# A change to a kernel

A Trainium2 kernel in raw Bass. Each change is traced through the code before it is run; then its result is given, and at the end why.

## The inputs

From the reference program:

~~~python
D_MODEL = 1024
BATCH = 1
SEQ = 512
DEPTH = 2
DEC_BATCH = 8
DEC_SEQ = 1
PAST_LEN = 256
PAGE_SIZE = 128
HEAD_DIM = 64
A_WIDTH = D_MODEL // 2
A_HEADS = A_WIDTH // HEAD_DIM
A_KV_HEADS = A_HEADS // 4
KV_WIDTH = A_KV_HEADS * HEAD_DIM
CMP_BLOCK = 32
CMP_STRIDE = CMP_BLOCK // 2
SEL_BLOCK = 64
SEL_TOP = 16
WINDOW = 512
FORCE_SCORE = 1.0e4
ROT_DIM = HEAD_DIM // 4
ROPE_THETA = 500000.0
B_WIDTH = D_MODEL // 4
CONV_W = 31
C_WIDTH = D_MODEL // 4
C_HEADS = C_WIDTH // HEAD_DIM
LORA_W = 32
LORA_A = 32
LORA_G = 64
RW_SPLITS = (C_WIDTH, C_WIDTH, C_WIDTH, LORA_W, LORA_A, LORA_G)
RW_COLS = sum(RW_SPLITS)
IN_SPLITS = (A_WIDTH,) + (KV_WIDTH,) * 6 + (3 * A_HEADS, B_WIDTH, B_WIDTH, RW_COLS)
IN_COLS = sum(IN_SPLITS)
D_FF = 11 * D_MODEL // 4
RMS_EPS = 1e-6
LN_EPS = 1e-5
GN_EPS = 64e-5
kernel_name = 'nsa_conv_rwkv7_hybrid_step'
~~~

The reference program's inputs, by name, type and shape:

~~~text
x_prompt: float32 [1, 512, 1024]
x_sample: float32 [8, 1, 1024]
cache_cmp_k: float32 [2, 20, 128, 2, 64]
cache_cmp_v: float32 [2, 20, 128, 2, 64]
cache_sel_k: float32 [2, 20, 128, 2, 64]
cache_sel_v: float32 [2, 20, 128, 2, 64]
cache_win_k: float32 [2, 8, 256, 2, 64]
cache_win_v: float32 [2, 8, 256, 2, 64]
state_conv: float32 [2, 8, 30, 256]
state_shift: float32 [2, 8, 896]
state_wkv: float32 [2, 8, 4, 64, 64]
page_table: int32 [8, 2]
w_in: float32 [2, 1024, 2712]
w_out: float32 [2, 1024, 1024]
norms: float32 [2, 6, 1024]
grp_norm: float32 [2, 1024]
ffn_gate: float32 [2, 2, 1024, 2816]
ffn_up: float32 [2, 2, 1024, 2816]
ffn_down: float32 [2, 2, 2816, 1024]
cmp_pe: float32 [2, 2, 32, 64]
cmp_w: float32 [2, 2, 2048, 64]
conv_w: float32 [2, 31, 256]
conv_b: float32 [2, 256]
conv_ln_g: float32 [2, 256]
conv_ln_b: float32 [2, 256]
conv_pw: float32 [2, 256, 256]
conv_pw_b: float32 [2, 256]
rw_mu: float32 [2, 896]
rw_w0: float32 [2, 256]
rw_w2: float32 [2, 32, 256]
rw_a0: float32 [2, 256]
rw_a2: float32 [2, 32, 256]
rw_g2: float32 [2, 64, 256]
rw_kk: float32 [2, 256]
rw_ka: float32 [2, 256]
rw_rk: float32 [2, 4, 64]
rw_ln_w: float32 [2, 256]
rw_ln_b: float32 [2, 256]
~~~

## The kernel

This version passes the check below. Parts that the changes do not touch are left out, as marked.

~~~python
from contextlib import ExitStack
import concourse.bass as bass
from concourse import mybir
import numpy as np
F32 = mybir.dt.float32
F32R = mybir.dt.float32r
I32 = mybir.dt.int32
ALU = mybir.AluOpType
ACT = mybir.ActivationFunctionType
X = mybir.AxisListType.X
P = 128
DEPTH, D, SEQ, DEC = 2, 1024, 512, 8
TOK = SEQ + DEC
HALF = TOK // 2
KC = D // P
DFF = 2816
FC = DFF // P
HD = 64
NQ, NKV = 8, 2
QT = SEQ // P
PAST, PAGE = 256, 128
NPAGE = PAST // PAGE
# ... lines 23 to 29 left out
CH = 64
# ... lines 31 to 36 left out
SCALE = HD ** -0.5
RMS_EPS, LN_EPS, GN_EPS = 1e-6, 1e-5, 64e-5
C_ID, C_ONES, C_BONES, C_ROT, C_CAUS, C_CMPM, C_DMASK, C_LVL, C_LT1, C_STR, C_INC, C_I2, C_COS, C_SIN, C_EPS, C_END = (
# ... lines 40 to 54 left out
    end = np.arange(NCMP) * CS + CB - 1
# ... lines 56 to 82 left out
V_GRP, V_CB, V_CLG, V_CLB, V_PWB, V_MU, V_W0, V_A0, V_KK, V_KA, V_RK, V_LW, V_LB = (
# ... lines 84 to 87 left out
U_UP = (0, 100)
U_DN = (44, 144)
U_IN, U_OUT, U_END = 68, 90, 168
KE = 6
# ... lines 92 to 100 stand in the diff
    "act_stage act_step ah_ready akv_mm akv_out bonus_in bonus_mm bonus_used cg_sig cmean cmp_out const_in "
    "conv_in conv_state_out conv_state_t croot csq cvar de_ready decayed dm_ready do_ready dp_ready dpt_out "
# ... lines 103 to 110 stand in the diff
    "wu_out wu_out_d wwin_in x_cos x_dec_out x_in x_ready x_rows_out x_t xc_a xc_d xc_p xc_t xh_ready xl_ready "
    "y_masked y_mm y_out y_st y_t z_ready z_used zb_ready "
).split()
PER = {
    "act_step": 18, "akv_mm": 2, "akv_out": 2, "bonus_mm": 1, "bonus_used": 1, "cg_sig": 1, "cmean": 1, "cmp_out": 2,
    "conv_in": 32, "conv_state_out": 1, "conv_state_t": 1, "croot": 2, "csq": 2, "cvar": 2, "de_ready": 3,
    "decayed": 2, "dm_ready": 3, "do_ready": 3, "dp_ready": 3, "dpt_out": 3, "dpt_ready": 3, "ds_ready": 3,
# ... lines 118 to 124 stand in the diff
    "st_ready": 16, "stack_out": 8, "stack_t": 8, "state_st": 80, "state_t": 1, "svpage_in": 256, "swk_ready": 2,
    "swk_t": 2, "tap": 62, "trans_mm": 2, "u_ready": 1, "unit_done": 168, "vc_t": 1, "vec_in": 256, "vec_t": 1,
    "vpage_in": 256, "wc_in": 64, "win_ready": 2, "wkv_st": 64, "wu_mm": 2, "wu_out": 1, "wu_out_d": 1, "wwin_in": 64,
    "x_cos": 6, "x_ready": 12, "xc_a": 2, "xc_d": 2, "xc_p": 4, "xc_t": 2, "y_masked": 12, "y_mm": 12, "z_ready": 5,
# ... lines 129 to 136 left out
    def at(self, name):
        return self.n.get(name, 0)
def trunk(nc, a, o):
    es = ExitStack()
    with es:
# ... lines 142 to 144 left out
        def S(name):
            return sems[name]
        reached = {}
        lay = [0]
        def at(name, n):
            return n + PER[name] * lay[0]
        def stage(name):
            group = next(g for g, names in MILESTONES.items() if name in names)
            return S(group), MILESTONES[group].index(name) + 1 + lay[0] * len(MILESTONES[group])
        def reach(name):
            sem, n = stage(name)
            group = next(g for g, names in MILESTONES.items() if name in names)
            n -= lay[0] * len(MILESTONES[group])
            assert reached.get(group, 0) == n - 1, f"{name} is out of order"
            reached[group] = n
            return sem
        fence = es.enter_context(nc.semaphore("fence"))
        ps = es.enter_context(nc.psum_tensor("ps", [P, 8, 512], F32))
# ... lines 163 to 172 left out
        merged = over("merged", at_x, 0, [P, KC, TOK])
# ... lines 174 to 181 left out
        big = over("big", at_a, 0, [P, FC * TOK])
# ... lines 183 to 189 left out
        cst = sb("cst", [P, C_END])
        vec = sb("vec", [P, 104])
        vn = sb("vn", [P, DEPTH * 6 * KC])
        sq = sb("sq", [P, 2, TOK])
        rstd = sb("rstd", [P, TOK])
        cr = sb("cr", [P, TOK])
        sg = sb("sg", [P, 2, TOK])
        pages = sb("pages", [1, DEC * NPAGE], I32)
# ... lines 198 to 201 left out
        ident = cst[:, C_ID:C_ID + P]
        ones = cst[:, C_ONES:C_ONES + P]
# ... lines 204 to 209 left out
            def link(ins):
                ins.then_inc(S(name), 1)
                eng.wait_ge(S(name), at(name, tally.up(name)))
# ... lines 213 to 311 left out
        def act_root(act, name, h):
            act.activation(rstd[:, half(h)], ps[:, 6 + h, 0:HALF], ACT.Sqrt, scale=1.0 / D,
                           bias=cst[:, C_EPS:C_EPS + 1]).then_inc(S(name), 1)
# ... lines 315 to 399 left out
        def sp_slot(sp, u, j=None):
            if u + U_END * lay[0] >= 4 or j is not None:
                sp.wait_ge(S("unit_done"), count(u - 3, j))
                if j is not None:
                    sp.sem_inc(fence, 1)
        def sp_unit(sp, u, src, nk=UK, j=None):
# ... lines 406 to 413 left out
        def act_unit(act, u, nk=UK, j=None):
            act.wait_ge(S(f"nat_full{slot(u)}"), landed(u, j))
            act.activation(wH[:, slot(u), 0:nk, :], nat[:, slot(u), 0:nk, :], ACT.Copy).then_inc(S("hi_ready"), 1)
# ... lines 417 to 443 left out
        def sp_ffn(sp, l, f):
            L = slice(l, l + 1)
# ... lines 446 to 467 left out
        def act_ffn(act, f):
            def chunk(c, j=None):
# ... lines 470 to 473 left out
                act.activation(sg[:, c, :], sg[:, c, :], ACT.Silu).then_inc(S("sg_ready"), 1)
                act.wait_ge(S("gm_ready"), chunks(f, c + 1, j))
                dst = actH[:, c:c + 1, :] if j is None else actH[:, bass.ds(j * 2 + c, 1), :]
                act.activation(dst, sg[:, c:c + 1, :], ACT.Copy).then_inc(S("ah_ready"), 1)
# ... lines 478 to 482 left out
        def dve_ffn(dve, f):
            def chunk(c, j=None):
# ... lines 485 to 499 left out
                dve.tensor_tensor(lo, sg[:, c:c + 1, :], hi.bitcast(F32), ALU.subtract).then_inc(S("gu_used"), 1)
# ... lines 501 to 517 left out
        def dve_out(dve, e, f, link=None):
# ... lines 519 to 533 left out
        def act_out(act, e, f):
            units = [u for u, *_ in dn_units(f)]
            for m in range(KC):
# ... lines 537 to 544 left out
                act.activation(halves(f_v[:, m, :]), pair(2 * (m % 2)), ACT.Copy).then_inc(S("f_out"), 1)
                act.activation(halves(sq[:, m % 2, :]), pair(2 * (m % 2)), ACT.Square).then_inc(S("fq_ready"), 1)
            act_end(act, e)
        xin = big[:, 0:QT * D].rearrange("p (i n) -> p i n", n=D)
        xin_d = big[0:DEC, QT * D:(QT + 1) * D]
        vst = sb("vst", [P, 2, P])
        vn_in = sq[0:DEPTH * 6 * KC, 0, 0:P]
        def sp_first(sp):
# ... lines 553 to 566 stand in the diff
            for c in range(KC):
                b = 2 * (c % 2)
                if c >= 2:
                    pe.wait_ge(S("x_rows_out"), c - 1)
                    pe.wait_ge(S("x_dec_out"), c - 1)
                for i in range(QT):
                    pe.transpose(ps[:, b, i * P:(i + 1) * P], xin[:, i, c * P:(c + 1) * P], ident)
                pe.transpose(ps[:, b + 1, 0:DEC], xin_d[:, c * P:(c + 1) * P], ident[0:DEC, 0:DEC]).then_inc(S("x_t"), 1)
            pe.wait_ge(S("x_rows_out"), KC)
            pe.wait_ge(S("x_dec_out"), KC)
        def act_first(act, c):
            act.wait_ge(S("x_t"), c + 1)
            act.activation(hT[:, c, 0:SEQ], ps[:, 2 * (c % 2), :], ACT.Copy).then_inc(S("x_rows_out"), 1)
        def dve_first(dve):
# ... lines 581 to 586 left out
            for c in range(KC):
                dve.wait_ge(S("x_t"), c + 1)
                dve.tensor_copy(hT[:, c, SEQ:TOK], ps[:, 2 * (c % 2) + 1, 0:DEC]).then_inc(S("x_dec_out"), 1)
        def sp_vectors(sp, l):
            L = slice(l, l + 1)
# ... lines 592 to 599 stand in the diff
                sp.dma_start(vst[V_GRP:V_GRP + 4, 0, g * HD:(g + 1) * HD],
                               a["grp_norm"][L, g * 256:(g + 1) * 256].rearrange("a (t d) -> (a t) d", d=HD))\
                    .then_inc(S("vec_in"), 16)
            put(V_GRP + 4, 4, a["grp_norm"][L, 512:1024].rearrange("a (c p) -> (a c) p", p=P))
# ... lines 604 to 609 left out
        def pe_vectors(pe):
            pe.wait_ge(S("vec_in"), at("vec_in", 16 * 16))
            pe.transpose(ps[:, 4, 0:V_END], vst[0:V_END, 0, :], ident[0:V_END, 0:V_END])
# ... lines 613 to 630 left out
        def act_last(act):
            for i in range(QT + 1):
                m = P if i < QT else DEC
                for n in range(2):
                    act.wait_ge(S("y_t"), 2 * i + n + 1)
                    act.activation(big[0:m, i * D + n * 512:i * D + (n + 1) * 512], ps[0:m, 2 * (i % 2) + n, :],
                                   ACT.Copy).then_inc(S("y_out"), 1)
        def sp_last(sp):
            for i in range(QT):
                sp.wait_ge(S("y_out"), 2 * i + 2)
                sp.dma_start(o["y_prompt"][0, i * P:(i + 1) * P, :], big[:, i * D:(i + 1) * D]).then_inc(S("y_st"), 16)
            sp.wait_ge(S("y_out"), 2 * QT + 2)
            sp.dma_start(o["y_sample"].rearrange("b t n -> (b t) n"), big[0:DEC, QT * D:(QT + 1) * D])\
                .then_inc(S("y_st"), 16)
            sp.wait_ge(S("y_st"), 16 * (QT + 1))
# ... lines 646 to 657 left out
        small = wks[:, 5632:6536]
        gates = wks[:, 6536:6656].rearrange("p (i n) -> p i n", n=3 * NQ)
# ... lines 660 to 677 left out
        def sp_project(sp, T, l):
            L = slice(l, l + 1)
# ... lines 680 to 698 left out
            for v in range(2):
                for g in range(2):
                    sp.dma_start(peN[:, v, g * HD:(g + 1) * HD], a["cmp_pe"][L, v].rearrange("a j d -> (a j) d"))\
                        .then_inc(S("pe_in"), 16)
# ... lines 703 to 705 left out
        def pe_project(pe, T):
            for c in range(4, NPROJ):
                if c == 5:
                    pe_conv_state_in(pe)
                pe.wait_ge(S("p_used"), at("p_used", c - 1 if c >= 6 else c - 3))
# ... lines 711 to 728 left out
        def pe_conv_state_in(pe):
            pe.wait_ge(S("conv_in"), at("conv_in", 32))
            pe.wait_ge(S("p_used"), at("p_used", 3))
# ... lines 732 to 736 left out
        def pe_turn(pe, first, last):
            for n in range(first, last):
                b = 6 if n < 2 else 2 * (n % 2)
                if n == 0:
                    pe.wait_ge(S("p_used"), at("p_used", 10))
                if n == 1:
                    pe.wait_ge(S("rot_used"), at("rot_used", 1))
                if n == 2:
                    pe.wait_ge(S("p_used"), at("p_used", NPROJ - 1))
                if n == 3:
                    pe.wait_ge(S("p_used"), at("p_used", NPROJ))
# ... lines 748 to 751 left out
        def pe_rows(pe, first, last):
            for i in range(first, last):
                m = P if i < QT else DEC
                b = 4 + 2 * (i % 2)
                if i == 0:
                    pe.wait_ge(S("p_used"), at("p_used", T_VW + 1))
# ... lines 758 to 811 left out
        def dve_rope(dve, T, link, first, last):
            for n in range(first, last):
# ... lines 814 to 819 left out
                dst = proj[:, t, :] if n < 2 else qrT[:, n - 2, :]
# ... lines 821 to 834 left out
        def sp_rows_out(sp, T, l):
            L = slice(l, l + 1)
            names = ("cmp_k", "cmp_v", "sel_k", "sel_v", "win_k", "win_v")
            sp.wait_ge(S("r_used"), at("r_used", 2 * (QT + 1)))
            for n, name in enumerate(names):
                sp.dma_start(o[f"p_{name}"][L].rearrange("a b (i p) g d -> p (a b i) (g d)", p=P),
                             rows[:, 0:QT, n * P:(n + 1) * P]).then_inc(S("rows_st"), 16)
                if n < 4:
                    dst = o[f"s_{name}"][L].rearrange("a b t g d -> (a b t) (g d)")
                else:
                    dst = o[f"s_{name}"][L, :, PAST - 1].rearrange("a b g d -> (a b) (g d)")
                    src = a[f"cache_{name}"][L, :, 1:PAST].rearrange("a b t g d -> (a b) (t g d)")
# ... lines 847 to 872 left out
        def dve_conv_end(dve, T, link):
# ... lines 874 to 881 left out
            dve.sem_inc(reach("conv_ready"), 1)
        def pe_conv_state(pe, T):
            pe.wait_ge(S("u_ready"), at("u_ready", 1))
            pe.wait_ge(S("r_used"), at("r_used", 2 * (QT + 1)))
# ... lines 886 to 892 left out
            pe.wait_ge(S("pe_in"), at("pe_in", 64))
# ... lines 894 to 900 left out
        def act_conv_state(act, T, link):
# ... lines 902 to 908 left out
            act.sem_inc(reach("state_rows"), 1)
        def sp_state_out(sp, T, l):
            L = slice(l, l + 1)
            sp.wait_ge(*stage("state_rows"))
            for dst, src in ((o["p_conv"][L].rearrange("a b j n -> (a b j) n"), cout[0:CW - 1, 0:256]),
# ... lines 914 to 918 left out
                sp.dma_start(dst, src).then_inc(S("state_st"), 16)
        def dve_conv_centre(dve, T, link):
            dve.wait_ge(S("cmean"), at("cmean", 1))
# ... lines 922 to 925 left out
            dve.sem_inc(reach("c_centered"), 1)
        def dve_conv_scale(dve, T, link):
# ... lines 928 to 933 left out
            dve.sem_inc(reach("c_scaled"), 1)
        def dve_conv_bias(dve, T, link):
# ... lines 936 to 940 left out
            dve.sem_inc(reach("ob_ready"), 1)
        def dve_conv_merge(dve, T, link):
# ... lines 943 to 949 left out
            dve.sem_inc(reach("conv_done"), 1)
        def act_conv_square(act, T, link):
            act.wait_ge(*stage("c_centered"))
            link(act.activation(sg[:, :, :], cT[:, :, :], ACT.Square))
            act.sem_inc(S("csq"), 1)
        def act_conv_root(act, T):
            act.wait_ge(S("cvar"), at("cvar", 1))
            act.activation(halves(cr[:, :]), pair(4), ACT.Sqrt, scale=1 / 256,
                           bias=cst[:, C_EPS + 1:C_EPS + 2]).then_inc(S("croot"), 1)
        def act_conv_silu(act, T, link):
            act.wait_ge(*stage("c_scaled"))
# ... lines 961 to 963 left out
            act.sem_inc(reach("c_act"), 1)
        def act_conv_sum(act, T, link):
            act.wait_ge(*stage("ob_ready"))
            link(act.activation(sg[:, :, :], cT[:, :, :], ACT.Square))
            act.sem_inc(S("csq"), 1)
        def act_conv_sum_root(act, T, link):
            act.wait_ge(S("cvar"), at("cvar", 2))
            act.activation(halves(cr[:, :]), pair(2), ACT.Sqrt, scale=1 / 256,
                           bias=cst[:, C_EPS:C_EPS + 1]).then_inc(S("croot"), 1)
        def pe_conv_mean(pe, T):
            pe.wait_ge(*stage("conv_ready"))
# ... lines 975 to 977 left out
            ins.then_inc(S("cmean"), 1)
# ... lines 979 to 983 left out
        def pe_conv_pw(pe, T):
            pe.wait_ge(S("pw_in"), at("pw_in", 16))
            pe.wait_ge(*stage("c_act"))
            pe.wait_ge(S("r_used"), at("r_used", 2 * (QT + 1)))
# ... lines 988 to 999 left out
        PT = wks[:, 2592:4640].rearrange("p (s g n) -> p s g n", s=2, g=2)
# ... lines 1001 to 1007 left out
        oacc = big[:, 0:QT * 512].rearrange("p (i n) -> p i n", n=512)
        kT = [proj[:, t, :] for t in (T_KS, T_KW)]
        qT = proj[:, T_Q:T_Q + 4, :]
        otmp = big[:, 3100:3612]
        page_k = big[:, 4096:6144].rearrange("p (x n) -> p x n", n=P)
# ... lines 1013 to 1017 left out
        wvd = mix[:, T_Q * TOK:T_Q * TOK + 2048].rearrange("p (x n) -> p x n", n=P)
        dP = small[0:64, 0:264]
        dPT = small[:, 264:456].rearrange("p (n m) -> p n m", n=3)
# ... lines 1021 to 1028 stand in the diff
        oD = small[:, 584:616].rearrange("p (t b) -> p t b", t=4)
        oD2 = small[:, 616:648].rearrange("p (t b) -> p t b", t=4)
        peT = wks[:, 4968:4968 + 2 * CB].rearrange("p (v j) -> p v j", v=2)
        peN = small[0:CB, 648:904].rearrange("p (v n) -> p v n", v=2)
        def sp_pages(sp, l, names, dsts, sem_name):
            for x in range(DEC * NPAGE):
                pg = sp.value_load(pages[0:1, x:x + 1], min_val=0, max_val=a[f"cache_{names[0]}"].shape[1] - 1)
                for name, dst in zip(names, dsts):
                    sp.dma_start(dst[:, x, :], a[f"cache_{name}"][slice(l, l + 1), bass.ds(pg, 1)]
                                 .rearrange("a b t g d -> t (a b) (g d)").squeeze(1)).then_inc(S(sem_name), 16)
        def sp_compress_w(sp, T, l, v):
            if v == 0:
                sp.wait_ge(*stage("wc_zero"))
# ... lines 1042 to 1046 left out
        def pool_compress_zero(pool, T, link):
            pool.wait_ge(S("unit_done"), at("unit_done", U_IN))
            link(pool.memset(big[:, 0:CB * P], 0.0))
            pool.sem_inc(reach("wc_zero"), 1)
        def by_phase(v):
            return v.rearrange("p (n s) -> p s n", s=CS)
        def pool_compress(pool, T, link):
            pool.wait_ge(S("unit_done"), at("unit_done", U_IN + NPROJ))
            for v in range(2):
                if v:
                    pool.wait_ge(S("win_ready"), at("win_ready", v))
                pool.tensor_copy(xc[:, :, 0:SEQ // CS], by_phase(proj[:, T_KC + v, 0:SEQ])).then_inc(S("xc_p"), 1)
                if v == 0:
                    pool.wait_ge(*stage("state_rows"))
                pool.tensor_copy(xc[:, :, XCOLS // CS:NB], by_phase(peT[:, v, :])).then_inc(S("xc_p"), 1)
        XB = (0, 1, 6, 7)
        def pe_compress_t(pe, T, v):
            if v == 0:
                pe.wait_ge(S("kpage_in"), at("kpage_in", DEC * NPAGE * 16))
                pe.wait_ge(*stage("state_rows"))
# ... lines 1067 to 1074 left out
        def pe_compress(pe, T, v):
            pe.wait_ge(S("wc_in"), at("wc_in", 32 * (v + 1)))
            pe.wait_ge(*stage("ob_ready"))
# ... lines 1078 to 1100 left out
        def dve_compress(dve, T, link, v):
# ... lines 1102 to 1104 left out
            dve.sem_inc(S("cmp_out"), 1)
        VB = (4, 5, 0)
        def pe_cmp_rows(pe, T):
            pe.wait_ge(S("cmp_out"), at("cmp_out", 2))
            pe.transpose(ps[0:NCMP, VB[0], 0:P], vcmp[:, 0:NCMP], ident)
            for b in range(DEC):
                o_ = P + b * P
# ... lines 1112 to 1114 left out
        def dve_cmp_rows(dve, T, link):
# ... lines 1116 to 1120 left out
            dve.sem_inc(reach("vc_ready"), 1)
            dve.wait_ge(*stage("gates_ready"))
        def act_gates(act, T, link):
            act.wait_ge(S("r_used"), at("r_used", 2 * (QT + 1)))
            act.activation(gates[:, 0:QT, :], rows[:, 0:QT, 768:792], ACT.Sigmoid)
            link(act.activation(gates[0:DEC, QT, :], rows[0:DEC, QT, 768:792], ACT.Sigmoid))
            act.sem_inc(reach("gates_ready"), 1)
# ... lines 1128 to 1130 left out
        def width_of(i, br):
            return P if br == CMPB else (128, 256, 512, 512)[i]
        UNITS = [(i, br, t) for i in range(QT) for br in range(3) for t in range(0, 4, 512 // width_of(i, br))]
        DONE = [max(n for n, v in enumerate(UNITS) if v[:2] == (k // 3, k % 3)) + 1 for k in range(3 * QT)]
        def heads_of(u):
            i, br, t0 = UNITS[u]
            w = width_of(i, br)
            return [(t0 + x, g, x * w) for x in range(512 // w) for g in range(2)]
        def pe_scores(pe, u):
# ... lines 1140 to 1142 left out
            if u >= 2:
                pe.wait_ge(S("p_exp"), at("p_exp", u - 1))
# ... lines 1145 to 1151 left out
        def pe_prompt(pe, T):
            pe.wait_ge(*stage("vc_ready"))
# ... lines 1154 to 1156 left out
            for u, (i, br, t0) in enumerate(UNITS):
                nk, nt, kk = keys_of(i, br)
                pe.wait_ge(S("p_exp"), at("p_exp", u + 1))
                if u:
                    pe.wait_ge(S("pt_a"), at("pt_a", u))
                    pe.wait_ge(S("pt_d"), at("pt_d", u))
                for t, g, c in heads_of(u):
                    for n in range(nt):
                        ins = pe.transpose(ps[0:kk, 4 + g, c + n * P:c + (n + 1) * P],
                                           prob[:, u % 2, g, c + n * P:c + n * P + kk], ident)
                ins.then_inc(S("pt_ready"), 1)
                if u + 2 < len(UNITS):
# ... lines 1169 to 1190 stand in the diff
            nk = keys_of(i, br)[0]
            act.wait_ge(S("nm_ready"), at("nm_ready", u + 1))
            if u >= 2:
                act.wait_ge(S("pt_ready"), at("pt_ready", u - 1))
            for t, g, c in heads_of(u):
                off = (i * 3 + br) * 8 + 2 * t + g
                n = 8 * (u % 2) + (g * 512 + c) // width_of(i, br)
                ins = act.activation(prob[:, u % 2, g, c:c + nk], ps[:, 2 * (u % 2) + g, c:c + nk], ACT.Exp,
                                     scale=SCALE, bias=negm[:, n:n + 1], accum_out=ssum[:, off:off + 1])
            ins.then_inc(S("p_exp"), 1)
        def turned(v, u):
            i, br, _ = UNITS[u]
            return v.rearrange("p (x w) -> p x w", w=width_of(i, br))[:, :, 0:keys_of(i, br)[1] * P]
        def act_prompt(act, T, link):
# ... lines 1205 to 1210 stand in the diff
                if u >= 2:
# ... lines 1212 to 1224 stand in the diff
            nk = keys_of(i, br)[0]
            w = width_of(i, br)
            b, m0 = 2 * (u % 2), 8 * (u % 2)
            dve.wait_ge(S("s_ready"), at("s_ready", u + 1))
            scores = ps[:, b:b + 2, :].rearrange("p b (x w) -> p (b x) w", w=w)
            nh = 1024 // w
            if br == CMPB:
                s, m = scores[:, :, 0:nk], cst[:, C_CMPM + i * NCMP:C_CMPM + (i + 1) * NCMP]
            else:
                s, m = scores[:, :, i * P:nk], cst[:, C_CAUS:C_CAUS + P]
            link(dve.tensor_tensor(s, s, m.unsqueeze(1).broadcast_to((P, nh, m.shape[1])), ALU.add))
# ... lines 1236 to 1253 stand in the diff
        def dve_prompt(dve, T, link):
            dve_softmax(dve, T, link, 0)
            for u, (i, br, _) in enumerate(UNITS):
                kk = keys_of(i, br)[2]
                if u + 1 < len(UNITS):
                    dve_softmax(dve, T, link, u + 1)
                dve.wait_ge(S("pt_ready"), at("pt_ready", u + 1))
# ... lines 1261 to 1266 stand in the diff
                    dve_rw_keys(dve, T, link, u - RW_KEY_UNIT)
            for k in range(3 * QT):
                if DONE[k] > len(UNITS) - 2:
                    dve_combine(dve, T, link, k)
# ... lines 1271 to 1296 stand in the diff
            link(pool.memset(wks[:, 1152:2176], 0.0))
            for n, q in enumerate((qT, qrT)):
                for g in range(2):
                    h = slice(g * HD, (g + 1) * HD)
                    dst = wks[h, 1152 + 512 * n:1152 + 512 * n + 576].rearrange("p (b x) -> p b x", x=72)
                    link(pool.tensor_copy(dst[:, :, 4 * g:4 * g + 4], q[h, :, SEQ:TOK].rearrange("p t b -> p b t")))
            pool.sem_inc(reach("qz_ready"), 1)
        def sp_decode_in(sp, T, l):
            def window(kind, dst):
                for n in range(2):
                    sp.dma_start(dst[:, 8 * n:8 * n + 8], a[f"cache_win_{kind}"][slice(l, l + 1), 4 * n:4 * n + 4]
# ... lines 1308 to 1310 left out
            sp.wait_ge(*stage("gates_ready"))
            sp.dma_start(gD, gates[0:DEC, QT, :]).then_inc(S("gD_in"), 16)
            sp.wait_ge(S("pt_ready"), at("pt_ready", len(UNITS)))
            sp.wait_ge(*stage("qz_ready"))
# ... lines 1315 to 1319 left out
            sp.wait_ge(S("pv_ready"), at("pv_ready", len(UNITS)))
            window("k", wkd)
            window("v", wvd)
        SCORES = (2, 6, 2)
        def pe_decode_keys(pe, T, br):
            n = br - 1
            if br == 1:
# ... lines 1327 to 1333 stand in the diff
                for y in range(4):
                    ins = pe.transpose(ps[:, x % 2, y * P:(y + 1) * P], (kpage, wkd)[n][:, 4 * x + y, :], ident)
                ins.then_inc(S("kd_t"), 1)
# ... lines 1337 to 1342 stand in the diff
                              start=b == 0, stop=b == DEC - 1, skip_group_check=True)
                for b in range(DEC):
                    ins = pe.matmul(ps[0:64, sb, PAST:PAST + DEC], qz[1][:, b, :], kT[n][:, SEQ:TOK],
                                    start=False, stop=b == DEC - 1, skip_group_check=True)
            else:
                for b in range(DEC):
                    off = SEQ // CS + b * (PAST // CS)
# ... lines 1350 to 1361 left out
        def pe_decode_values(pe, T, br):
# ... lines 1363 to 1366 left out
            for b in range(DEC):
                c = slice(b * NQ, (b + 1) * NQ)
# ... lines 1369 to 1372 left out
            if br:
                off = 384 if br == 1 else 640
                ins = pe.matmul(ps[:, 7, 0:64], rows[0:DEC, QT, off:off + P], dPT[0:DEC, 2, :],
                                start=False, stop=br == 2, skip_group_check=True)
            ins.then_inc(S("do_ready"), 1)
        def pe_decode(pe, T):
# ... lines 1379 to 1390 stand in the diff
            pe_rw_decode(pe, T, 3)
            pe_decode_scores(pe, T, 2)
            pe_decode_values(pe, T, 1)
            pe_decode_turn(pe, T, 2)
# ... lines 1395 to 1397 left out
            pe.wait_ge(S("osq_ready"), at("osq_ready", 1))
            for t in range(4):
                ins = pe.matmul(ps[:, 6, 0:DEC], ones, oD2[:, t, :], start=t == 0, stop=t == 3)
            ins.then_inc(S("oss_ready"), 1)
        def act_decode_keys(act, T, br):
            for x in range(4):
# ... lines 1404 to 1406 left out
                act.activation(kdT[:, x * 512:(x + 1) * 512], ps[:, x % 2, :], ACT.Copy).then_inc(S("kd_out"), 1)
        def act_decode_exp(act, T, link, br):
            act.wait_ge(S("dm_ready"), at("dm_ready", br + 1))
            nk = PAST + DEC if br else NCMP_D
            link(act.activation(dP[:, 0:nk], ps[0:64, SCORES[br], 0:nk], ACT.Exp, scale=SCALE, bias=dst_[:, 1:2],
                                accum_out=dst_[:, 2:3]))
            act.sem_inc(S("de_ready"), 1)
# ... lines 1414 to 1421 stand in the diff
            act.wait_ge(*stage("oD_ready"))
            act.activation(oD2, oD, ACT.Square).then_inc(S("osq_ready"), 1)
            act.wait_ge(S("oss_ready"), at("oss_ready", 1))
            act.activation(small[:, 0:DEC], ps[:, 6, 0:DEC], ACT.Sqrt, scale=1 / 512, bias=cst[:, C_EPS:C_EPS + 1])\
                .then_inc(S("odroot"), 1)
        def dve_decode_max(dve, T, link, br):
            dve.wait_ge(S("ds_ready"), at("ds_ready", br + 1))
            sb, nk = SCORES[br], PAST + DEC if br else NCMP_D
            if br:
                s = ps[0:64, sb, PAST:PAST + DEC]
                link(dve.tensor_tensor(s, s, cst[0:64, C_DMASK:C_DMASK + DEC], ALU.add))
            link(dve.tensor_reduce(dst_[:, 0:1], ps[0:64, sb, 0:nk], X, ALU.max))
            link(dve.tensor_scalar(dst_[:, 1:2], dst_[:, 0:1], -SCALE, None, ALU.mult))
            dve.sem_inc(S("dm_ready"), 1)
        def dve_decode_weigh(dve, T, link, br):
            nk = PAST + DEC if br else NCMP_D
            if br == 0:
                dve.wait_ge(S("gD_in"), at("gD_in", 16))
# ... lines 1440 to 1443 left out
            dve.sem_inc(S("dp_ready"), 1)
        def dve_decode_turned(dve, T, link, br):
# ... lines 1446 to 1451 left out
            dve.sem_inc(S("dpt_out"), 1)
        def dve_decode(dve, T, link):
# ... lines 1454 to 1480 left out
            dve.sem_inc(reach("oD_ready"), 1)
            dve_rw_keys(dve, T, link, 13)
            dve_rw_decay(dve, T, link, 1)
            dve.wait_ge(S("odroot"), at("odroot", 1))
# ... lines 1485 to 1490 left out
            dve.sem_inc(reach("attn_done"), 1)
# ... lines 1492 to 1531 left out
        def sp_rwkv(sp, T, l):
            L = slice(l, l + 1)
            sp.wait_ge(S("rows_st"), at("rows_st", 16 * 14))
            sp.wait_ge(S("state_st"), at("state_st", 16 * 5))
            sp.wait_ge(*stage("sd_new"))
# ... lines 1537 to 1545 left out
        def pe_lora(pe, T, first, last):
            pe.wait_ge(S("lora_w_in"), at("lora_w_in", 3 * 16))
            pe.wait_ge(*stage("lora_act"))
# ... lines 1549 to 1558 left out
        def pe_kk_norm(pe, T):
            for m in range(2):
                pe.wait_ge(S("kksq"), at("kksq", m + 1))
                if m == 0:
                    pe.wait_ge(S("cmp_out"), at("cmp_out", 1))
# ... lines 1564 to 1566 left out
        def act_lora_in(act, T, link):
            act.wait_ge(*stage("lora_in"))
            act.activation(xm[0:32, 6, :], xm[0:32, 6, :], ACT.Tanh)
            link(act.activation(xm[64:128, 6, :], xm[64:128, 6, :], ACT.Sigmoid))
            act.sem_inc(reach("lora_act"), 1)
        def act_kk_square(act, T, link):
            act.wait_ge(*stage("kk_raw"))
            for m in range(2):
                act.activation(tt[:, m, :], nkk[:, m, :], ACT.Square).then_inc(S("kksq"), 1)
        def act_kk_root(act, T, link):
            for m in range(2):
                act.wait_ge(S("kkss"), at("kkss", m + 1))
                act.activation(halves(tt[:, m, :]), pair(4 - 2 * m), ACT.Sqrt).then_inc(S("kkroot"), 1)
        def act_lora(act, T, link):
            act.wait_ge(*stage("conv_done"))
            for x in range(6):
                m = x // 3
                act.wait_ge(S("lora_mm"), at("lora_mm", x + 1))
                dst = halves((wdec, aa, gate)[x % 3][:, m, :])
                src = pair(2 + 4 * (x % 2))
                if x % 3 == 2:
                    act.activation(dst, src, ACT.Copy).then_inc(S("lora_out"), 1)
                else:
                    bias = (V_W0, V_A0)[x % 3] + m
# ... lines 1591 to 1593 left out
            act.sem_inc(reach("w_ready"), 1)
# ... lines 1595 to 1685 left out
                dve.sem_inc(reach("sd_new"), 1)
# ... lines 1687 to 1842 left out
        def dve_rw_chunks(dve, T, link):
            dve.wait_ge(S("rows_st"), at("rows_st", 16 * 14))
            masks = (cst[:, C_STR:C_STR + HD], cst[:, C_INC:C_INC + HD])
            for m in range(2):
                for n in range(2):
                    dve.wait_ge(S("mat_mm"), at("mat_mm", 2 * m + n + 1))
                    src = ps[:, 4 + 2 * n:6 + 2 * n, :].rearrange("p b (c s t) -> p (b c) s t", s=2, t=CH)
# ... lines 1850 to 1919 left out
        def act_rw_out(act, T, link):
            act.wait_ge(*stage("g_centered"))
            link(act.activation(tr, oT, ACT.Square))
            act.sem_inc(S("gsq"), 1)
            act_unit(act, U_OUT + 2, KE)
            act.wait_ge(S("gvar"), at("gvar", 1))
            for m in range(2):
                ins = act.activation(halves(oR[:, m, :]), pair(2 * m), ACT.Sqrt, scale=1 / HD,
                                     bias=cst[:, C_EPS + 2:C_EPS + 3])
            link(ins)
            act.sem_inc(S("groot"), 1)
# ... lines 1931 to 1937 left out
            act.sem_inc(S("gsq"), 1)
# ... lines 1939 to 2035 left out
                tile(m, 0).then_inc(S("fb_mm"), 1)
            tile(6, 1).then_inc(S("fb_mm"), 1)
# ... lines 2038 to 2235 left out
~~~

## The check

Each version is built for the chip and then run in the instruction-level simulator with its race detector on. The run must end, and the outputs must be finite and agree with the reference within bounds. A version can fail by a data race, a semaphore race, a deadlock, NaN or inf, wrong values, a read of memory that it has not written, or a refusal by the build. The simulator fills memory that was never written with NaN and refuses most reads of bytes that still belong to an earlier tile. The race detector takes semaphore waits and drains, with what follows from them, as order. Queue order serves between TensorE's matmuls and transposes, except in the row-tile case below; on another engine it does not order a compute instruction's write after an earlier compute instruction's read, whatever the distance. It also counts as data races, when nothing orders them, two engines on one PSUM bank and 32-partition quadrant, reads included; two matmuls from different row tiles of one tiling mode into one bank and quadrant; and two Pool instructions in which different Q7 cores both read or both write the same 16 partitions, the cores being counted from each operand's start partition. A wait on an engine's compute instruction covers its earlier compute instructions. Most reads of SBUF or PSUM bytes last written under another tensor's name are refused, padding included.

## Change 1, to the kernel above

~~~diff
--- before.py
+++ after.py
@@ -92,9 +92,9 @@
 DN_K = ((0, 8), (8, 8), (16, 6))
 MILESTONES = {
     "dve_stage": ("conv_ready", "c_centered", "c_scaled", "ob_ready", "lora_in", "kk_raw", "conv_done",
-                  "vc_ready", "oacc_ready", "on_ready", "sd_new", "oD_ready", "attn_done",
+                  "vc_ready", "oacc_ready", "sd_new", "oD_ready", "attn_done",
                   "bonus_in", "g_centered", "oc_ready", "merged_ready"),
-    "act_stage": ("c_act", "state_rows", "lora_act", "gates_ready", "w_ready", "oroot"),
+    "act_stage": ("c_act", "state_rows", "lora_act", "gates_ready", "w_ready", "osquared", "oroot"),
     "pool_stage": ("wc_zero", "qz_ready"),
 }
 SIGNALS = (
@@ -103,8 +103,8 @@
     "dpt_ready ds_ready dve_stage dve_step dx_mm f_half f_out fa_out fb_mm fb_out fn_ready fq_ready froot fs_done "
     "gD_in gm_ready gmean gr_ready groot gsq gu_used gvar h_ready hh_out hi_ready hq_ready hroot hs_used kd_out "
     "kd_t kkroot kksq kkss kpage_in lo_ready lora_in lora_mm lora_out lora_w_in mat_mm mats_ready mh_ready "
-    "ml_ready nat_full0 nat_full1 nat_full2 nat_full3 nm_ready norms_in o_mm o_out o_used odroot om_ready "
-    "osq_ready oss_ready ot_ready p_exp p_used page_in pe_in pool_stage pool_step pt_a pt_d pt_ready pv_ready "
+    "ml_ready nat_full0 nat_full1 nat_full2 nat_full3 nm_ready o_mm o_out o_used odroot "
+    "osq_ready oss_ready osum co_ready cb_t cb_out p_exp p_used pe_in pool_stage pool_step pt_a pt_d pt_ready pv_ready "
     "pw_in pw_ready qr_ready r_ready r_used recip rest_in rope_in rot_ready rot_used rows_st rw_in s_ready sd_in "
     "sg_ready skpage_in sq_added st_mm st_ready stack_out stack_t state_st state_t svpage_in swk_ready swk_t tap "
     "trans_mm u_ready unit_done ur_ready vc_t vec_in vec_t vn_ready vn_t vpage_in wc_in win_ready wkv_st wu_mm "
@@ -118,7 +118,7 @@
     "dve_step": 221, "dx_mm": 10, "fa_out": 8, "fb_mm": 8, "gD_in": 16, "gmean": 1, "groot": 2, "gsq": 2, "gvar": 2,
     "hh_out": 2, "kd_out": 8, "kd_t": 8, "kkroot": 2, "kksq": 2, "kkss": 2, "kpage_in": 256, "lora_mm": 6,
     "lora_out": 6, "lora_w_in": 48, "mat_mm": 4, "mats_ready": 4, "mh_ready": 8, "ml_ready": 8, "nm_ready": 26,
-    "o_mm": 2, "o_out": 2, "o_used": 12, "odroot": 1, "om_ready": 4, "osq_ready": 1, "oss_ready": 1, "ot_ready": 4,
+    "o_mm": 2, "o_out": 2, "o_used": 12, "odroot": 1, "osq_ready": 1, "oss_ready": 1, "osum": 1, "co_ready": 12, "cb_t": 12, "cb_out": 12,
     "p_exp": 26, "p_used": 22, "pe_in": 64, "pool_step": 11, "pt_a": 26, "pt_d": 26, "pt_ready": 26, "pv_ready": 26,
     "pw_in": 16, "pw_ready": 1, "qr_ready": 6, "r_ready": 5, "r_used": 10, "rope_in": 16, "rot_ready": 6,
     "rot_used": 6, "rows_st": 224, "rw_in": 16, "s_ready": 26, "sd_in": 32, "skpage_in": 256, "st_mm": 14,
@@ -553,14 +553,13 @@
             for v, src in ((cst[:, 0:C_BONES], a["const"][:, 0:C_BONES]),
                            (cst[:, C_EPS:C_END], a["const"][:, C_EPS:C_END])):
                 sp.dma_start(v, src).then_inc(S("const_in"), 16)
-            sp.dma_start(vn_in, a["norms"].rearrange("l n (c p) -> (l n c) p", p=P)).then_inc(S("norms_in"), 16)
+            sp.dma_start(vn_in, a["norms"].rearrange("l n (c p) -> (l n c) p", p=P)).then_inc(S("const_in"), 16)
             sp.dma_start(xin, a["x_prompt"].rearrange("b (i p) n -> p (b i) n", p=P)).then_inc(S("x_in"), 16)
             sp.dma_start(xin_d, a["x_sample"].rearrange("b t n -> (b t) n")).then_inc(S("x_in"), 16)
-            sp.dma_start(pages[:, :], a["page_table"].rearrange("(o b) n -> o (b n)", o=1)).then_inc(S("page_in"), 16)
+            sp.dma_start(pages[:, :], a["page_table"].rearrange("(o b) n -> o (b n)", o=1)).then_inc(S("rest_in"), 16)
             sp.dma_start(cst[:, C_BONES:C_EPS], a["const"][:, C_BONES:C_EPS]).then_inc(S("rest_in"), 16)
         def pe_first(pe):
-            pe.wait_ge(S("const_in"), 32)
-            pe.wait_ge(S("norms_in"), 16)
+            pe.wait_ge(S("const_in"), 48)
             n = DEPTH * 6 * KC
             pe.transpose(ps[:, 4, 0:n], vn_in, ident[0:n, 0:n]).then_inc(S("vn_t"), 1)
             pe.wait_ge(S("x_in"), 32)
@@ -592,8 +591,7 @@
             if l:
                 sp.wait_ge(S("vec_t"), l)
             else:
-                sp.wait_ge(S("page_in"), 16)
-                sp.wait_ge(S("rest_in"), 16)
+                sp.wait_ge(S("rest_in"), 32)
             def put(row, n, src, slot=0):
                 sp.dma_start(vst[row:row + n, slot, :], src).then_inc(S("vec_in"), 16)
             for g in range(2):
@@ -1021,8 +1019,9 @@
         negm = small[:, 700:716]
         mx = small[:, 716:732]
         ssum = small[:, 464:560]
-        coef = small[:, 560:568]
-        osq = small[:, 568:572]
+        coefs = [small[:, 560:568], small[:, 456:464]]
+        cb = big[:, 2048:3072].rearrange("p (s n) -> p s n", s=2)
+        osq = [sg[:, :, 0:512], sq[:, :, 0:512]]
         gD = small[0:64, 572:575]
         dst_ = small[0:64, 576:580]
         cbias = small[:, 580:582]
@@ -1169,22 +1168,35 @@
                     pe_scores(pe, u + 2)
                 if u:
                     pe_values(pe, u - 1)
+                if u in DONE:
+                    pe_spread(pe, DONE.index(u))
             pe_values(pe, len(UNITS) - 1)
+            pe_spread(pe, 3 * QT - 1)
+        def pe_spread(pe, k):
+            pe.wait_ge(S("co_ready"), at("co_ready", k + 1))
+            if k:
+                pe.wait_ge(S("o_used"), at("o_used", k))
+            c = coefs[k % 2].rearrange("p (t g) -> p t g", g=2)
+            for t in range(4):
+                ins = pe.transpose(ps[:, 6 + (k + 1) % 2, t * P:(t + 1) * P],
+                                   c[:, t, :].unsqueeze(2).broadcast_to((P, 2, HD)), ident)
+            ins.then_inc(S("cb_t"), 1)
         def pe_values(pe, u):
             i, br, t0 = UNITS[u]
             nk, nt, kk = keys_of(i, br)
             pe.wait_ge(S("pt_a"), at("pt_a", u + 1))
             pe.wait_ge(S("pt_d"), at("pt_d", u + 1))
             k = 3 * i + br
-            if t0 == 0 and k >= 2:
-                pe.wait_ge(S("o_used"), at("o_used", k - 1))
-            for t, g, c in heads_of(u):
-                h = 2 * t + g
-                for n in range(nt):
+            if t0 == 0 and k:
+                pe.wait_ge(S("cb_out"), at("cb_out", k))
+            w = width_of(i, br)
+            nh = 512 // w
+            for n in range(nt):
+                for g in range(2):
                     v = vcr[0:kk] if br == CMPB else rows[:, n, 384 if br == 1 else 640:][:, 0:P]
-                    ins = pe.matmul(ps[:, 6 + k % 2, h * HD:(h + 1) * HD],
-                                    PT[0:kk, u % 2, g, c + n * P:c + (n + 1) * P],
-                                    v[:, g * HD:(g + 1) * HD], start=n == 0, stop=n == nt - 1)
+                    x = PT[0:kk, u % 2, g, :].rearrange("p (x w) -> p x w", w=w)[:, :, n * P:(n + 1) * P]
+                    o_ = ps[g * HD:(g + 1) * HD, 6 + k % 2, t0 * P:(t0 + nh) * P].rearrange("p (x q) -> p x q", q=P)
+                    ins = pe.matmul(o_, v[:, g * HD:(g + 1) * HD], x, start=n == 0, stop=n == nt - 1)
             ins.then_inc(S("pv_ready"), 1)
         def act_exps(act, u):
             i, br, _ = UNITS[u]
@@ -1205,6 +1217,8 @@
             act_exps(act, 0)
             for u, (i, br, _) in enumerate(UNITS):
                 kk = keys_of(i, br)[2]
+                if u - 1 in DONE:
+                    act_spread(act, DONE.index(u - 1))
                 if u + 1 < len(UNITS):
                     act_exps(act, u + 1)
                 act.wait_ge(S("pt_ready"), at("pt_ready", u + 1))
@@ -1212,13 +1226,23 @@
                     act.wait_ge(S("pv_ready"), at("pv_ready", u - 1))
                 act.activation(turned(PT[0:kk, u % 2, 0, :], u), turned(ps[0:kk, 4, :], u), ACT.Copy)\
                     .then_inc(S("pt_a"), 1)
+            for k in range(3 * QT):
+                if DONE[k] > len(UNITS) - 2:
+                    act_spread(act, k)
+        def act_spread(act, k):
+            act.wait_ge(S("cb_t"), at("cb_t", k + 1))
+            if k >= 2:
+                act.wait_ge(S("o_used"), at("o_used", k - 1))
+            act.activation(cb[:, k % 2, :], ps[:, 6 + (k + 1) % 2, :], ACT.Copy).then_inc(S("cb_out"), 1)
         def act_prompt_squares(act, T, link):
             act.wait_ge(*stage("oacc_ready"))
             for i in range(QT):
-                ins = act.activation(sg[:, 0, 0:512], oacc[:, i, :], ACT.Square, accum_out=osq[:, i:i + 1])
-                link(ins)
+                ins = act.activation(osq[i // 2][:, i % 2, :], oacc[:, i, :], ACT.Square)
+            link(ins)
+            act.sem_inc(reach("osquared"), 1)
         def act_prompt_root(act, T, link):
-            link(act.activation(osq, osq, ACT.Sqrt, scale=1 / 512, bias=cst[:, C_EPS:C_EPS + 1]))
+            act.wait_ge(S("osum"), at("osum", 1))
+            link(act.activation(cr[:, 0:512], ps[:, 6, :], ACT.Sqrt, scale=1 / 512, bias=cst[:, C_EPS:C_EPS + 1]))
             act.sem_inc(reach("oroot"), 1)
         def dve_softmax(dve, T, link, u):
             i, br, _ = UNITS[u]
@@ -1236,18 +1260,23 @@
             link(dve.tensor_reduce(mx[:, m0:m0 + nh], scores[:, :, 0:nk], X, ALU.max))
             dve.tensor_scalar(negm[:, m0:m0 + nh], mx[:, m0:m0 + nh], 0.1 * NEG, -SCALE, ALU.max, ALU.mult)\
                 .then_inc(S("nm_ready"), 1)
+        def dve_coef(dve, T, link, k):
+            i, br = k // 3, k % 3
+            coef = coefs[k % 2]
+            dve.wait_ge(S("p_exp"), at("p_exp", DONE[k]))
+            if k >= 2:
+                dve.wait_ge(S("cb_t"), at("cb_t", k - 1))
+            link(dve.tensor_scalar(coef, ssum[:, k * 8:k * 8 + 8], 1e-30, None, ALU.max))
+            link(dve.reciprocal(coef, coef))
+            c2 = coef.rearrange("p (t g) -> p t g", g=2)
+            dve.tensor_tensor(c2, c2, gates[:, i, :].rearrange("p (g t r) -> p t g r", g=2, r=3)[:, :, :, br],
+                              ALU.mult).then_inc(S("co_ready"), 1)
         def dve_combine(dve, T, link, k):
             i, br = k // 3, k % 3
             dve.wait_ge(S("pv_ready"), at("pv_ready", DONE[k]))
-            link(dve.tensor_scalar(coef, ssum[:, k * 8:k * 8 + 8], 1e-30, None, ALU.max))
-            link(dve.reciprocal(coef, coef))
-            c2 = coef.rearrange("p (t g) -> p t g", g=2)
-            link(dve.tensor_tensor(c2, c2, gates[:, i, :].rearrange("p (g t r) -> p t g r", g=2, r=3)[:, :, :, br],
-                                   ALU.mult))
-            f = coef.unsqueeze(2).broadcast_to((P, NQ, HD))
-            src = ps[:, 6 + k % 2, :].rearrange("p (h d) -> p h d", d=HD)
+            dve.wait_ge(S("cb_out"), at("cb_out", k + 1))
             dst = oacc[:, i, :] if br == 0 else otmp
-            dve.tensor_tensor(dst.rearrange("p (h d) -> p h d", d=HD), src, f, ALU.mult).then_inc(S("o_used"), 1)
+            dve.tensor_tensor(dst, ps[:, 6 + k % 2, :], cb[:, k % 2, :], ALU.mult).then_inc(S("o_used"), 1)
             dve.wait_ge(S("o_used"), at("o_used", k + 1))
             if br:
                 link(dve.tensor_tensor(oacc[:, i, :], oacc[:, i, :], otmp, ALU.add))
@@ -1261,6 +1290,8 @@
                 if u >= 2:
                     dve.wait_ge(S("pv_ready"), at("pv_ready", u - 1))
                 dve.tensor_copy(turned(PT[0:kk, u % 2, 1, :], u), turned(ps[0:kk, 5, :], u)).then_inc(S("pt_d"), 1)
+                if u + 1 in DONE:
+                    dve_coef(dve, T, link, DONE.index(u + 1))
                 if u - 1 in DONE:
                     dve_combine(dve, T, link, DONE.index(u - 1))
                 if RW_KEY_UNIT <= u < RW_KEY_UNIT + RW_KEY_PARTS:
@@ -1271,26 +1302,23 @@
             dve.sem_inc(reach("oacc_ready"), 1)
         def dve_prompt_norm(dve, T, link):
             dve.wait_ge(*stage("oroot"))
-            link(dve.reciprocal(osq, osq))
-            for i in range(QT):
-                link(dve.tensor_scalar(oacc[:, i, :], oacc[:, i, :], osq[:, i:i + 1], None, ALU.mult))
-            dve.sem_inc(reach("on_ready"), 1)
+            link(dve.reciprocal(cr[:, 0:512], cr[:, 0:512]))
         def dve_prompt_out(dve, T, link):
             dve.wait_ge(S("state_st"), at("state_st", 5 * 16))
+            r = cr[:, 0:512].rearrange("p (i q) -> p i q", q=P)
             for t in range(4):
-                dve.wait_ge(S("ot_ready"), at("ot_ready", t + 1))
-                dve.tensor_scalar(merged[:, t, 0:SEQ], ps[:, t % 2, :], vec[:, V_GRP + t:V_GRP + t + 1], None, ALU.mult)\
-                    .then_inc(S("om_ready"), 1)
-            dve.wait_ge(S("om_ready"), at("om_ready", 4))
-        def pe_prompt_out(pe, T):
-            pe.wait_ge(*stage("on_ready"))
-            for t in range(4):
-                if t >= 2:
-                    pe.wait_ge(S("om_ready"), at("om_ready", t - 1))
-                for i in range(QT):
-                    heads = oacc[:, i, t * P:(t + 1) * P]
-                    ins = pe.transpose(ps[:, t % 2, i * P:(i + 1) * P], heads, ident)
-                ins.then_inc(S("ot_ready"), 1)
+                ins = dve.scalar_tensor_tensor(out=merged[:, t, 0:SEQ].rearrange("p (i q) -> p i q", q=P),
+                                               in0=oacc[:, :, t * P:(t + 1) * P],
+                                               scalar=vec[:, V_GRP + t:V_GRP + t + 1], in1=r,
+                                               op0=ALU.mult, op1=ALU.mult)
+            link(ins)
+        def pe_prompt_sums(pe, T):
+            pe.wait_ge(*stage("osquared"))
+            for n, v in enumerate(osq):
+                for t in range(4):
+                    ins = pe.matmul(ps[:, 6, 2 * n * P:2 * (n + 1) * P].rearrange("p (i q) -> p i q", q=P), ones,
+                                    v[:, :, t * P:(t + 1) * P], start=t == 0, stop=t == 3)
+            ins.then_inc(S("osum"), 1)
         def pool_qz(pool, T, link):
             pool.wait_ge(S("win_ready"), at("win_ready", 2))
             pool.wait_ge(S("qr_ready"), at("qr_ready", 6))
@@ -1327,7 +1355,6 @@
                 pe.wait_ge(S("skpage_in"), at("skpage_in", DEC * NPAGE * 16))
             else:
                 pe.wait_ge(S("wwin_in"), at("wwin_in", 64))
-                pe.wait_ge(S("om_ready"), at("om_ready", 4))
             for x in range(4):
                 if x >= 2 or br == 2:
                     pe.wait_ge(S("kd_out"), at("kd_out", 4 * n + x - 1))
@@ -1337,6 +1364,8 @@
         def pe_decode_scores(pe, T, br):
             n, sb = br - 1, SCORES[br]
             if br:
+                if br == 1:
+                    pe.wait_ge(*stage("oroot"))
                 pe.wait_ge(S("kd_out"), at("kd_out", 4 * (n + 1)))
                 for b in range(DEC):
                     pe.matmul(ps[0:64, sb, 0:PAST], qz[1][:, b, :], kdT[:, b * PAST:(b + 1) * PAST],
@@ -1379,12 +1408,12 @@
             pe.wait_ge(*stage("qz_ready"))
             pe_decode_scores(pe, T, 0)
             pe_rw_decode(pe, T, 0)
+            pe_prompt_sums(pe, T)
             pe_decode_keys(pe, T, 1)
             pe_decode_turn(pe, T, 0)
             pe_rw_decode(pe, T, 1)
             pe_decode_scores(pe, T, 1)
             pe_decode_values(pe, T, 0)
-            pe_prompt_out(pe, T)
             pe_rw_decode(pe, T, 2)
             pe_decode_turn(pe, T, 1)
             pe_decode_keys(pe, T, 2)
@@ -1414,8 +1443,8 @@
         def act_decode(act, T, link):
             act_prompt_squares(act, T, link)
             act_decode_exp(act, T, link, 0)
+            act_prompt_root(act, T, link)
             act_decode_keys(act, T, 1)
-            act_prompt_root(act, T, link)
             act_decode_exp(act, T, link, 1)
             act_decode_keys(act, T, 2)
             act_decode_exp(act, T, link, 2)
~~~

### Trace

1. The hunks, in order:
 - MILESTONES: "on_ready" leaves dve_stage; "osquared" enters act_stage before "oroot".
 - SIGNALS: norms_in, page_in, om_ready and ot_ready leave; osum, co_ready, cb_t and cb_out enter.
 - PER: om_ready and ot_ready leave; osum 1 and co_ready/cb_t/cb_out 12 enter. "dve_step": 221 is context; the act_step line is outside the hunk.
 - sp_first, pe_first, sp_vectors: const_in reaches 48 and rest_in 32.
 - Buffers: two coef slots (small 560:568 and 456:464), cb = big[:, 2048:3072], osq in sg and sq.
 - pe_prompt, pe_spread, pe_values: output now lies as [g d, t q] in banks 6/7; coefficients go to the other bank.
 - act_prompt, act_spread, squares, root.
 - dve_coef, dve_combine, dve_prompt_norm, dve_prompt_out.
 - pe_prompt_sums replaces pe_prompt_out; decode keys, scores and call orders change.

2. Startup. const_in gets three DMAs of 16, and pe_first waits for 48, the total; rest_in gets two, and `sp.wait_ge(S("rest_in"), 32)` is the total. A full total is a sound wait on DMA completions. Other waiters on const_in, if any, would be in left-out lines.

3. Units. The widths give 3, 5, 9 and 9 units for i = 0..3, 26 in all, so DONE = 1, 2, 3, 4, 6, 8, 9, 13, 17, 18, 22, 26.

4. Can the new handshake lock in layer 0? At PE u=1, values 0 fill bank 6, and spread 0 needs co_ready 1, which DVE gives at u=0 after p_exp 1. At PE u=2, values 1 need cb_out 1: ACT at u=2 starts with spread 0 on cb_t 1. Spread 1 needs o_used 1: DVE at u=2 combines k=0 after pt_ready 3, which PE issued earlier in the same trip. In the middle, spread 6 comes at PE u=9 and needs o_used 6, from combine 5 at DVE u=9; that needs cb_out 6, from ACT at u=9 on cb_t 6, from PE u=8. At the end, coef 11 comes at DVE u=25, PE spreads 11 after its loop, ACT's tail takes DONE[11]=26 > 24, and so does DVE's tail. The loop closes.

5. Banks 6 and 7. Spread k writes bank 6+(k+1)%2, last read by combine k-1, and waits o_used k. Values k+1 overwrite that bank only after cb_out k+1, so ACT's read is done. Combine k reads the other bank. In pe_values the g=0 and g=1 groups are open together, but they write partitions 0-63 and 64-127; the Trainium skill's PSUM page calls groups in different quadrants of one bank independent. A later unit's start clears bits, not data.

6. Slots. coefs[k%2] is rewritten after cb_t k-1, which is spread k-2. cb[:, k%2] is rewritten after o_used k-1, which is combine k-2. cb ends at 3072, below otmp at 3100, and starts where oacc ends. small 456:464 sits between dPT (to 456) and ssum (from 464). ACT and DVE both write these bytes before they are read.

7. Values. out = v.T @ x gives d on partitions 64g.. and queries in columns t*128+q. The spread's transpose puts coef[q, t, g] at the same place. Sums over t and partitions land at column i*128+q of bank 6, divided by 512, and r is read back in that order. The result matches merged[:, t]. scalar_tensor_tensor has both tensor inputs in SBUF from partition 0.

8. Sums. PE waits osquared. ACT needs osum for the root, and before it only decode exp 0, whose scores PE issues earlier. Bank 6 is reused by scores 1 only after `pe.wait_ge(*stage("oroot"))`. The om_ready wait removed before keys 2 guarded banks 0/1 against DVE reads that no longer exist. The body of pe_rw_decode and the order of calls inside dve_decode are left out.

9. Do the per-layer counts still hold? `at` returns `n + PER[name] * lay[0]`, and link does `ins.then_inc(S(name), 1)` and then `eng.wait_ge(S(name), at(name, tally.up(name)))`. With DEPTH = 2, layer 1's first link on DVE therefore waits for PER["dve_step"] + 1. That constant must equal the number of DVE links in layer 0. The names passed to link sit in left-out lines; dve_step and act_step fit the printed uses.

10. DVE links before the change, in the touched functions: dve_combine has 3 for each of 12 k, plus one where br is nonzero (8), which is 44; dve_prompt_norm has 1 + 4 = 5; dve_prompt_out has none. Total 49. After: dve_coef has 2 × 12 = 24, its third instruction incrementing co_ready instead; combine keeps 8; norm has 1; out has `link(ins)`, 1. Total 34. The count falls by 15.

11. The passing code needs 221 to be exact, so layer 0 now raises dve_step to 206. The diff leaves "dve_step": 221. In layer 1 the first DVE link raises it to 207 and waits for 222. DVE does not reach its next instruction, so no further increment can come.

12. The same for ACT: squares had 4 links and the root 1; now they have 1 and 1, a fall of 3. act_step stays 18 in PER, so layer 0 ends at 15; the first ACT link of layer 1 brings 16 and waits for 19. Each stale constant, taken alone, makes its engine wait for increments only that engine's own later instructions could make.

13. Could something printed make up the difference? The new semaphores have right totals: co_ready, cb_t and cb_out 12, osum 1, o_used 12. Nothing printed adds to dve_step or act_step outside link, and the hunk touching PER keeps 221. A builder assertion on the tally would be in left-out lines and is not assumed.

14. Layer 0 should run through: the spread handshake and the banks close. The stale constants stop layer 1 on every schedule, first on whichever of DVE or ACT meets its first link. Forecast: a hang in layer 1, with a build-time tally check as the lesser alternative.

Verdict before the run: it deadlocks (chance of passing: 6 in 100).

### Result

The version was refused by the build.

~~~text
AssertionError: matmul: the stationary operand (lhsT) lowers to [[8192, 128], [1, 2], [0, 64]], which must be a [K, M] pattern with exactly one free dimension (got 3 dims including the partition dim); slice or rearrange lhsT so its free dims merge (the compiler back end: "RHS AP can only have one free dimension")
  line 2197, in _: pe_mixer(pe, T)
  line 2133, in pe_mixer: pe_prompt(pe, T)
  line 1172, in pe_prompt: pe_spread(pe, DONE.index(u))
  line 1181, in pe_spread: ins = pe.transpose(ps[:, 6 + (k + 1) % 2, t * P:(t + 1) * P],
~~~

## Trying a fix

The build refuses the transpose in `pe_spread`: its input is the stationary operand. `c[:, t, :].unsqueeze(2).broadcast_to((P, 2, HD))` lowers after the partition pair [8192, 128] to [1, 2] for g and [0, 64] for d. Two steps of 1 and 0 cannot merge, and one free dimension is required. A repair must give the same coefficient rows with one free dimension. One transpose per g repeats column 2*t+g, pattern [0, 64], into partitions g*64 to g*64+63; this needs no buffer and no new handshake. The other printed stationary operands have one free dimension. Behind it lie the stale link totals of steps 10 to 12: DVE loses 49-34 = 15, ACT 5-2 = 3, so `dve_step` becomes 206 and `act_step` 15.

~~~diff
--- before.py
+++ after.py
@@ -113,8 +113,8 @@
 ).split()
 PER = {
-    "act_step": 18, "akv_mm": 2, "akv_out": 2, "bonus_mm": 1, "bonus_used": 1, "cg_sig": 1, "cmean": 1, "cmp_out": 2,
+    "act_step": 15, "akv_mm": 2, "akv_out": 2, "bonus_mm": 1, "bonus_used": 1, "cg_sig": 1, "cmean": 1, "cmp_out": 2,
     "conv_in": 32, "conv_state_out": 1, "conv_state_t": 1, "croot": 2, "csq": 2, "cvar": 2, "de_ready": 3,
     "decayed": 2, "dm_ready": 3, "do_ready": 3, "dp_ready": 3, "dpt_out": 3, "dpt_ready": 3, "ds_ready": 3,
-    "dve_step": 221, "dx_mm": 10, "fa_out": 8, "fb_mm": 8, "gD_in": 16, "gmean": 1, "groot": 2, "gsq": 2, "gvar": 2,
+    "dve_step": 206, "dx_mm": 10, "fa_out": 8, "fb_mm": 8, "gD_in": 16, "gmean": 1, "groot": 2, "gsq": 2, "gvar": 2,
     "hh_out": 2, "kd_out": 8, "kd_t": 8, "kkroot": 2, "kksq": 2, "kkss": 2, "kpage_in": 256, "lora_mm": 6,
     "lora_out": 6, "lora_w_in": 48, "mat_mm": 4, "mats_ready": 4, "mh_ready": 8, "ml_ready": 8, "nm_ready": 26,
@@ -1179,6 +1179,7 @@
             c = coefs[k % 2].rearrange("p (t g) -> p t g", g=2)
             for t in range(4):
-                ins = pe.transpose(ps[:, 6 + (k + 1) % 2, t * P:(t + 1) * P],
-                                   c[:, t, :].unsqueeze(2).broadcast_to((P, 2, HD)), ident)
+                for g in range(2):
+                    ins = pe.transpose(ps[g * HD:(g + 1) * HD, 6 + (k + 1) % 2, t * P:(t + 1) * P],
+                                       c[:, t, g:g + 1].broadcast_to((P, HD)), ident)
             ins.then_inc(S("cb_t"), 1)
         def pe_values(pe, u):
~~~

Each stationary operand now has one free dimension of 64, and the two transposes fill the same 128 partitions. `cb_t` is still raised once per spread, on the last one. The link totals match the printed changes. The risks are a refusal of a zero step or of a transpose into partition 64, a link total that left-out lines change, and a race in left-out decode code on bank 6 or on `sq`, `sg` and `cr`. A pass is somewhat more likely than not. Chance of passing: 62 in 100.

The patched version was refused by the build.

~~~text
DOES NOT COMPILE: (Matmult: I-5837)Source Kernel "kernel:"File "kernel.py",line 1182 [INTERNAL_ERROR] [NCC_IBIR151] PSUM partition on transpose matrix multiplication outputs must be 0, got partition 64 instead!
[cut]
~~~

### A second try, on top of the first

The first fault is gone: the one-dimension message no longer appears, and the zero-step operand got as far as the compiler back end. The patch fell short by its own choice of instruction. Line 1182 is in the transpose of `pe_spread`; the message wants PSUM partition 0 for a transpose's output and got 64. With `HD` = 64, g = 1 starts its output at partition 64. A repair that keeps one instruction per g must reach the upper half without transpose mode. `pe.matmul` with the repeated column as stationary and `ident` as moving operand computes the sum over p of c[p] * ident[p, q], which is c[q] in each of the 64 rows. `pe_values` already sends ordinary matmuls to both halves. Each is a group of its own, so start and stop are both true. The rest of the stack text is cut.

~~~diff
--- before.py
+++ after.py
@@ -1180,6 +1180,6 @@
             for t in range(4):
                 for g in range(2):
-                    ins = pe.transpose(ps[g * HD:(g + 1) * HD, 6 + (k + 1) % 2, t * P:(t + 1) * P],
-                                       c[:, t, g:g + 1].broadcast_to((P, HD)), ident)
+                    ins = pe.matmul(ps[g * HD:(g + 1) * HD, 6 + (k + 1) % 2, t * P:(t + 1) * P],
+                                    c[:, t, g:g + 1].broadcast_to((P, HD)), ident, start=True, stop=True)
             ins.then_inc(S("cb_t"), 1)
         def pe_values(pe, u):
~~~

The output halves, the order and the single rise of `cb_t` stay as they were, and the transpose rule no longer applies. The coefficients are finite: the sums are floored at 1e-30 and the gates are sigmoids, so products with the identity's zeros add nothing. Clearing bits for each t leaves finished columns' data alone. What remains is the risk in the link totals and in left-out decode code on the shared banks and buffers, neither of which has been run yet. Chance of passing: 66 in 100.

The patched version passed the check.

The run confirms the whole patched version, though not on a chip; no run tested the two link totals alone, so the hang they prevent was not shown. The patch cures the fault and adds no wait. It keeps the change and gives up only the single transpose per t: eight matmuls replace four transposes in each spread. `dve_coef` could instead write the coefficients out 64 times side by side, at the price of SBUF and a larger DVE write.

## Why change 1 failed

The deciding rule comes from the build: a stationary operand has one free dim, and a transpose's data is that operand. Here the step over g is 1 and the step over d is 0, and the two dims do not merge. Before the change, the transposes shown in full took one contiguous run as data, such as `oacc[:, i, t * P:(t + 1) * P]`.

The build's second rule, met only by the first patch, holds a transpose's PSUM output to a start at partition 0; the ordinary float32 matmuls of `pe_values` and of the second patch are free of it.

The trace in hindsight. Step 7 went wrong: "The spread's transpose puts coef[q, t, g] at the same place." It settled the values and took the operand as legal. It checked the partitions of `scalar_tensor_tensor`, but never lowered the broadcast `c[:, t, :]` slice into steps and counts, nor asked which transpose operand is stationary.

Step 14 therefore had layer 0 run through, when no program is built. Its forecast and the verdict put the hang first; the only build refusal it allowed for was a tally check.

Steps 9 to 12 hold as arithmetic, and the patched version carries their results, 206 and 15. The hang itself was not run. The unit counts in step 3 and the handshake in step 4 recount correctly.

To carry over. When a change feeds a broadcast or rearranged view to a transpose or as a matmul's lhsT, write its lowered [step, count] list and check that the free dims merge into one, before tracing the synchronisation. For a transpose, check also that its output starts at partition 0.
